# A change to a kernel

A Trainium2 kernel in Tile. Each change is traced through the code before it is run; then its result is given, and at the end why.

## The inputs

From the reference program:

~~~python
D_MODEL = 1024
BATCH = 1
SEQ = 512
DEPTH = 1
DEC_BATCH = 8
DEC_SEQ = 8
PAST_LEN = 4096
PAGE_SIZE = 128
N_MEM = 256
CONV_WIDTH = 3
D_CONV = D_MODEL
RWKV_HEAD = 64
RWKV_HEADS = D_MODEL // RWKV_HEAD
D_RWKV = RWKV_HEADS * RWKV_HEAD
DECAY_LORA = 64
ICL_LORA = 64
MEM_HEADS = 4
MEM_HEAD_DIM = D_MODEL // MEM_HEADS
D_MEM = MEM_HEADS * MEM_HEAD_DIM
N_BRANCH = 3
D_SHIFT = 3 * D_RWKV + DECAY_LORA + ICL_LORA
D_IN = 4 * D_CONV + D_SHIFT + D_RWKV + 2 * D_MEM + N_BRANCH * D_MODEL
NORM_EPS = 1e-6
GN_EPS = RWKV_HEAD * 1e-5
kernel_name = 'hybrid_shortconv_rwkv7_memxattn_step'
_first_inputs = setup_inputs
_narrow_inputs = setup_inputs
~~~

The reference program's inputs, by name, type and shape:

~~~text
x_prompt: float32 [1, 512, 1024]
x_sample: float32 [8, 8, 1024]
mem_prompt: float32 [1, 256, 1024]
cache_mem_k: float32 [1, 8, 256, 4, 256]
cache_mem_v: float32 [1, 8, 256, 4, 256]
state_conv: float32 [1, 8, 2, 1024]
state_shift: float32 [1, 8, 3200]
state_wkv: float32 [1, 8, 16, 64, 64]
norm_in: float32 [1, 1024]
w_in: float32 [1, 1024, 13440]
conv_w: float32 [1, 3, 1024]
conv_b: float32 [1, 1024]
shift_mu: float32 [1, 3200]
decay_w0: float32 [1, 1024]
decay_up: float32 [1, 64, 1024]
icl_a0: float32 [1, 1024]
icl_up: float32 [1, 64, 1024]
k_k: float32 [1, 1024]
k_a: float32 [1, 1024]
r_k: float32 [1, 16, 64]
ln_x_g: float32 [1, 1024]
ln_x_b: float32 [1, 1024]
norm_mem: float32 [1, 1024]
w_mem_kv: float32 [1, 1024, 2048]
w_branch: float32 [1, 3, 1024, 1024]
w_out: float32 [1, 1024, 1024]
norm_final: float32 [1024]
~~~

## The kernel

This version passes the check below. Parts that the changes do not touch are left out, as marked.

~~~python
from contextlib import ExitStack
import numpy as np
import concourse.bass as bass
import concourse.tile as tile
from concourse import mybir
from concourse._compat import with_exitstack
F32 = mybir.dt.float32
F32R = mybir.dt.float32r
AF = mybir.ActivationFunctionType
ALU = mybir.AluOpType
AX = mybir.AxisListType
PSUM = bass.MemoryType.PSUM
DRAM = bass.MemoryType.DRAM
TICK = [0]
KBUF = (7, 9)
KB = 2
WARM = 12
XS = (2, 3, 5, 6)
AH = 3
LK = 1
XL2 = 4
MLAG = 51
XLAG = 19
CB = 2
MANUAL = {mybir.EngineType.PE}
T = 576
HT = 288
CD = float(np.exp(-0.5))
PCOL = {}
# ... lines 30 to 35 left out
NPAR = _n
CCOL = {}
# ... lines 38 to 41 left out
NCONST = _n
WH, WB, WC, WG, WP, WGR, WQ, WGM, WM = 0, 8, 16, 24, 32, 57, 65, 73, (81, 89, 97)
def v3(t):
    return t.rearrange("p (h t) -> p h t", h=2)
def pr(t):
    return v3(t)[:, :, 0:256]
def sm(t):
    return v3(t)[:, :, 256:288]
def cs(c):
    return slice(c * 64, c * 64 + 64)
def c9(t):
    return t.rearrange("p (c t) -> p c t", t=64)
def f2(t, c):
    return t[:, c].rearrange("p n t -> p (n t)")
PARTS = ((slice(0, 256), 256), (slice(256, 576), 320))
@with_exitstack
def hybrid_step(ctx, tc, x_nat, x_t, mem_t, w_in, w_br, w_mk, w_mv, w_o, kc, vc, swkv,
# ... lines 59 to 61 left out
    V, S, G, TE, DMA = (nc.vector, nc.scalar, nc.gpsimd, nc.tensor, nc.sync)
    def tt(e, out, a, b, op):
        e.tensor_tensor(out=out, in0=a, in1=b, op=op)
    def stt(out, a, s, b, op0, op1):
        V.scalar_tensor_tensor(out=out, in0=a, scalar=s, in1=b, op0=op0, op1=op1)
    def act(out, in_, f=AF.Copy, **k):
        S.activation(out, in_, f, **k)
    ctx.enter_context(tc.manual_schedule(engines=MANUAL))
    cst = ctx.enter_context(tc.tile_pool(name="cst", bufs=1))
    wp = ctx.enter_context(tc.tile_pool(name="wp", bufs=2))
    keep = ctx.enter_context(tc.tile_pool(name="keep", bufs=1))
    drp = ctx.enter_context(tc.tile_pool(name="drp", bufs=2, space=DRAM))
    pm = ctx.enter_context(tc.tile_pool(name="pm", bufs=2, space=PSUM))
    psd = ctx.enter_context(tc.tile_pool(name="psd", bufs=2, space=PSUM))
    pch = ctx.enter_context(tc.tile_pool(name="pch", bufs=1, space=PSUM))
    NC1 = CCOL["init"][0]
    idt = cst.tile([128, 128], F32, name="idt")
    NX = NC1 - 128
    con = cst.tile([128, NX + 200 + 128 + T // 2], F32, name="con", tag="cx")
    par = cst.tile([128, NPAR], F32, name="par")
    DMA.dma_start(out=par, in_=par_d)
    def cc(n):
        a, b = CCOL[n]
        return con[:, a - 128:b - 128]
    def pc(n, j):
        a = PCOL[n][0] + j
        return par[:, a:a + 1]
    def pcs(n):
        a, b = PCOL[n]
        return par[:, a:b]
# ... lines 92 to 94 left out
    nhalf = cst.tile([128, 16], F32, name="nhalf")
# ... lines 96 to 100 left out
    omm = cst.tile([128, 25], F32, name="omm")
    V.tensor_scalar(omm, pcs("mu"), -1.0, 1.0, op0=ALU.mult, op1=ALU.add)
    w0h = cst.tile([128, 16], F32, name="w0h")
    a, b = PCOL["w0"][0], PCOL["a0"][1]
    V.tensor_scalar(w0h, par[:, a:b], 0.5, None, op0=ALU.mult)
    kah = cst.tile([128, 16], F32, name="kah")
    V.tensor_scalar(kah[:, 0:8], pcs("k_a"), 0.5, None, op0=ALU.mult)
    V.tensor_scalar(kah[:, 8:16], pcs("k_a"), -0.5, 1.0, op0=ALU.mult, op1=ALU.add)
    cvo = cst.tile([128, 8, 18], F32, name="cvo")
    sho = cst.tile([128, 25, 9], F32, name="sho")
    xh = keep.tile([128, 8, T], F32R, name="xh", tag="s1")
    xl = keep.tile([128, 8, T], F32R, name="xl", tag="s2")
    def inv_rms(tr, ntok, half, pool, ones, lags, out):
        nt = (ntok + 127) // 128
        sq = pool.tile([128, ntok], F32, name="sq")
        for k in range(8):
            t = pool.tile([128, ntok], F32, name="xn", bufs=2)
            act(sq if k == 0 else t, tr[k], AF.Square)
            if k:
                tt(V, sq, sq, t, ALU.add)
        yield lags[0]
        z = psd.tile([128, 512], F32, name="s")
        ss = pool.tile([128, nt], F32, name="ss")
        rs = pool.tile([128, nt], F32, name="rs%d" % nt)
        for i in range(nt):
            n = min(128, ntok - i * 128)
            TE.matmul(z[0:n, i:i + 1], sq[:, i * 128:i * 128 + n], ones[:, 0:1], start=True, stop=True)
        nf = ntok // 128
        for q in (slice(0, nf), slice(nf, nt))[:1 + (nt > nf)]:
            n = 128 if q.start == 0 else ntok - nf * 128
            V.tensor_scalar(ss[0:n, q], z[0:n, q], 1.0 / 1024, 1e-6, op0=ALU.mult, op1=ALU.add)
            tt(G, rs[0:n, q], ss[0:n, q], nhalf[0:n, q], ALU.pow)
        dgs = []
        for i in range(nt):
            n = min(128, ntok - i * 128)
            dg = pool.tile([128, 128], F32, name="dg%d" % i)
# ... lines 137 to 139 left out
        bc = [pch.tile([128, 512], F32, name=n) for n in "co"[:ntok // half]]
        for i in range(nt):
            n = min(128, ntok - i * 128)
            t0 = i * 128
            while t0 < i * 128 + n:
                h = t0 // half
                t1 = min(i * 128 + n, (h + 1) * half)
                TE.matmul(bc[h][:, t0 - h * half:t1 - h * half], ones[0:n],
                          dgs[i][0:n, t0 - i * 128:t1 - i * 128], start=True, stop=True)
                t0 = t1
        out += [rs, bc]
    lw = [cst.tile([128, 1024], F32R, name="lw%d" % i) for i in range(2)]
    up, dn = slice(0, 64), slice(64, 128)
    def stacks(out, a, b):
        act(out[0][up], a[up])
        act(out[1][dn], a[dn])
        act(out[0][dn], b[dn])
        act(out[1][up], b[up])
    def lora_weights(pool):
        for i in range(2):
            cols = slice(512 * i, 512 * i + 512)
            a, b = (pool.tile([128, 512], F32, name="lt", bufs=4) for _ in range(2))
            DMA.dma_start(out=a, in_=lora_d[:, cols])
            DMA.dma_start(out=b[up], in_=lora_d[dn, cols])
            DMA.dma_start(out=b[dn], in_=lora_d[up, cols])
            stacks([w[:, cols] for w in lw], a, b)
            for o, q in ((0, dn), (1, up)):
                tt(V, lw[o][q, cols], b[q], lw[o][q, cols].bitcast(F32), ALU.subtract)
    lo_eng = [G]
    nload = [0]
    def wload(src, pool=wp, bufs=(3, 3)):
        out = []
        for i in range(2):
            w = pool.tile([128, 512], F32, name="w", bufs=bufs[0])
            DMA.dma_start(out=w, in_=src[:, i * 512:i * 512 + 512])
            h = pool.tile([128, 512], F32R, name="wh", bufs=bufs[1])
            l = pool.tile([128, 512], F32R, name="wl", bufs=bufs[1])
            act(h, w)
            tt(lo_eng[nload[0] % len(lo_eng)], l, w, h.bitcast(F32), ALU.subtract)
            nload[0] += 1
            out.append((h, l))
        return out
    def mm(src, rh=None, rl=None, n=HT, ps=None, parts=None):
# ... lines 183 to 186 left out
        if ps is None:
            ps = pm.tile([128, 2, 512], F32, name="m")
        for k in range(8):
            h, l = parts[k // 4]
            f = slice(k % 4 * 128, k % 4 * 128 + 128)
            for i, (a, b) in enumerate(((h, rh), (h, rl), (l, rh))):
                for hf in range(nh):
# ... lines 194 to 198 left out
    def m3(ps):
        return ps[:, :, 0:HT]
    class Lane:
        def __init__(self):
            self.q, self.cur, self.wait = [], None, 0
        def busy(self):
            return self.cur is not None or bool(self.q)
        def step(self):
            if self.wait > 0:
                self.wait -= 1
                return
            if self.cur is None:
                if not self.q:
                    return
                self.cur = self.q.pop(0)
            try:
                self.wait = next(self.cur) or 0
            except StopIteration:
                self.cur, self.wait = None, 0
    chain_lane, post_lane, prep_lane, inv_lane, mrg_lane = (Lane() for _ in range(5))
    lanes = [chain_lane, post_lane, mrg_lane, inv_lane, prep_lane]
    def drive(main):
        for _ in main:
            TICK[0] += 1
            for ln in lanes:
                ln.step()
    SLOTS = ("s3", "s3c", "s3d", "s3b")
    with tc.tile_pool(name="xi", bufs=1) as xi:
        mtr = xi.tile([128, 8, 256], F32, name="mtr")
        trs = [keep.tile([128, 2, T], F32, name="tr", tag=t) for t in SLOTS]
        tr = [trs[k // 2][:, k % 2, :] for k in range(8)]
        ones = xi.tile([128, 128], F32, name="ones")
        V.memset(ones, 1.0)
        mh = xi.tile([128, 8, 256], F32R, name="mh")
        ml = xi.tile([128, 8, 256], F32R, name="ml")
        def mem():
            for k in range(8):
                g = pc("norm_mem", k)
                act(mh[:, k, :], mtr[:, k, :], scale=g)
                stt(ml[:, k, :], mtr[:, k, :], g, mh[:, k, :].bitcast(F32), ALU.mult, ALU.subtract)
        mrs, xrs = [], []
        kst = keep.tile([128, 8, 256], F32, name="kst", tag="s4")
        bcs = xi.tile([128, 256], F32, name="bcs")
        def mem_rms():
            yield from inv_rms([mtr[:, k, :] for k in range(8)], 256, 256, xi, ones, (MLAG, 8), mrs)
            act(bcs, mrs[1][0][:, 0:256])
        def norm_x():
            yield from inv_rms(tr, T, HT, xi, ones, (XLAG, XL2), xrs)
            for k in range(8):
                xn = xi.tile([128, T], F32, name="xn", bufs=2)
                for h in range(2):
                    stt(v3(xn)[:, h], v3(tr[k])[:, h], pc("norm_in", k), xrs[1][h][:, 0:HT], ALU.mult, ALU.mult)
                act(xh[:, k, :], xn)
                tt(V, xl[:, k, :], xn, xh[:, k, :].bitcast(F32), ALU.subtract)
        def kout(j, ps):
            while not mrs:
                yield 0
            tt(V, kst[:, j, :], ps[:, j % 2, 0:256], bcs, ALU.mult)
            if j % 4 == 3:
                S.dma_start(out=o_mk[j - 3:j + 1].rearrange("j p m -> p j m"), in_=kst[:, j - 3:j + 1, :])
        def ahead(n):
            if n < 8:
                nxt.append(wload(w_mk[n].rearrange("p k f -> p (k f)"), xi, KBUF))
            elif n < 16:
                nxt.append(wload(w_mv[n - 8], xi, KBUF))
        nxt = []
        def load_x(j):
            for i in range(4):
                if XS[i] == j:
                    DMA.dma_start(out=trs[i], in_=x_t[:, 2 * i:2 * i + 2])
                    if i == 3:
                        prep_lane.q.append(norm_x())
        def kv():
            z = psd.tile([128, 512], F32, name="s")
            for _ in range(WARM):
                TE.matmul(z[:, 0:128], ones, ones, start=True, stop=True)
            DMA.dma_start(out=mtr[:, 0], in_=mem_t[:, 0])
            ahead(0)
# ... lines 277 to 283 left out
            for j in range(8):
                if j % 2 == 0:
                    ps = pm.tile([128, 2, 512], F32, name="m")
# ... lines 287 to 290 left out
            pv = [pm.tile([128, 2, 512], F32, name="m") for _ in range(2)]
            for k in range(8):
# ... lines 293 to 300 left out
                for q in range(4):
                    t, n = (q // 2, q % 2) if k == 7 else (q % 2, q // 2)
                    h, l = parts[n]
                    ts = slice(t * 128, t * 128 + 128)
                    for i, (a, b) in enumerate(((mh, h), (mh, l), (ml, h))):
                        TE.matmul(pv[t][:, n, :], a[:, k, ts], b,
                                  start=(k == 0 and i == 0), stop=(k == 7 and i == 2))
                    yield
            for t in range(2):
                st = xi.tile([128, 1024], F32, name="vst")
# ... lines 311 to 317 left out
    def slots(tag, n):
        t = keep.tile([128, n, T], F32, name="t" + tag, tag=tag)
        return [t[:, j, :] for j in range(n)]
    yc = sum((slots(t, 2) for t in SLOTS[:3]), [])
    orw = slots("s4", 7)
    el = ctx.enter_context(tc.tile_pool(name="el", bufs=1, reuse_waits="tile"))
    def etile(tag, dt=F32, **k):
        return el.tile([128, T], dt, name="e" + tag, tag=tag, **k)
    QT = ("r", "k", "A", "B", "C", "D", "E1", "F")
    qt = []
    def queries():
        for j in range(8):
            ps = yield from mm(w_in[WQ + j])
            t = etile(QT[j])
            act(v3(t), m3(ps), scale=1.0 / 16)
            qt.append(t)
            yield "tile"
    with ExitStack() as rctx:
        shf = rctx.enter_context(tc.tile_pool(name="shf", bufs=1, reuse_waits="tile"))
        rw = rctx.enter_context(tc.tile_pool(name="rw", bufs=2, reuse_waits="tile"))
        cvp = rctx.enter_context(tc.tile_pool(name="cvp", bufs=1, reuse_waits="tile"))
        def shift(ps, idx, out, flat=True):
            E = shf.tile([128, 513 + 72], F32, name="E", tag="E")
# ... lines 341 to 343 left out
            act(E[:, 1:513].rearrange("p (h t) -> p h t", h=2), ps[:, :, 0:256], scale=mu)
            act(Es[:, :, 0:1], shp[:, idx, :].unsqueeze(2), scale=mu)
            for hf in range(2):
                act(Es[:, 4 * hf:4 * hf + 4, 1:9],
# ... lines 348 to 352 left out
            if flat:
                out = c9(out)
                stt(out[:, 0:8].rearrange("p (h c) t -> p h (c t)", h=2), ps[:, :, 0:256], om,
                    E[:, 0:512].rearrange("p (h t) -> p h t", h=2), ALU.mult, ALU.add)
            for hf in range(2):
                if not flat:
                    stt(out[:, 4 * hf:4 * hf + 4], c9(ps[:, hf, 0:256]), om,
                        c9(E[:, 256 * hf:256 * hf + 256]), ALU.mult, ALU.add)
                stt(out[:, 8, 32 * hf:32 + 32 * hf].rearrange("p (b t) -> p b t", t=8),
                    ps[:, hf, 256:288].rearrange("p (b t) -> p b t", t=8), om,
                    Es[:, 4 * hf:4 * hf + 4, 0:8], ALU.mult, ALU.add)
        def conv(j):
            U = cvp.tile([128, 514 + 80], F32, name="U")
# ... lines 366 to 369 left out
            c = cvp.tile([128, T], F32, name="c")
# ... lines 371 to 384 left out
            def up(i):
                return U[:, i:i + 512].rearrange("p (h t) -> p h t", h=2)
            def us(i, hf):
                return Us[:, 4 * hf:4 * hf + 4, i:i + 8]
            def ys(hf):
                return v3(y)[:, hf, 256:288].rearrange("p (b t) -> p b t", t=8)
# ... lines 391 to 394 left out
            for i in (1, 2):
                stt(pr(y), up(i), w[i], pr(y), ALU.mult, ALU.add)
                for hf in range(2):
                    stt(ys(hf), us(i, hf), w[i], ys(hf), ALU.mult, ALU.add)
            yield "tile"
            ps = yield from mm(w_in[WB + j])
# ... lines 401 to 403 left out
            th = cvp.tile([128, T], F32, name="c")
            act(v3(th), m3(ps), AF.Tanh, scale=0.5)
            stt(v3(th), v3(th), 1.0, m3(ps), ALU.add, ALU.mult)
            tt(G, y, y, th, ALU.mult)
            yield "tile"
        lxt = keep.tile([128, 2, T], F32R, name="lx", tag="s3b")
        lx = [lxt[:, i, :] for i in range(2)]
        xlo = [keep.tile([128, T], F32R, name="xlo", tag="s4b"),
               rw.tile([128, T], F32R, name="xlo1", bufs=1)]
        blkr = rw.tile([128, 128], F32R, name="blkr", bufs=1)
        def lora():
            act(blkr, cc("blk"))
            ps = yield from mm(w_in[WP + 24])
            lor, swp = etile("A"), etile("B")
            shift(ps, 24, lor)
            act(lor[up], lor[up], AF.Tanh)
            S.dma_start(out=swp[dn], in_=lor[up])
            S.dma_start(out=swp[up], in_=lor[dn])
            stacks(lx, lor, swp)
            for o, (a, b) in enumerate(((lor, swp), (swp, lor))):
                tt(V, xlo[o][up], a[up], lx[o][up].bitcast(F32), ALU.subtract)
                tt(V, xlo[o][dn], b[dn], lx[o][dn].bitcast(F32), ALU.subtract)
        sb = rw.tile([128, 2, 128], F32, name="sb", bufs=1)
        G.memset(sb, 0.0)
        zini = rw.tile([108, 352], F32, name="zini", bufs=1)
        S.dma_start(out=zini, in_=const_d[0:108, NC1:NC1 + 352])
        osb = []
        for i in range(2):
            t = rw.tile([128, 5, 2, 64], F32, name="osb%d" % i, bufs=1)
            G.memset(t[64:128, 4], 0.0)
            osb.append(t)
        sel8 = cc("sel").unsqueeze(2).to_broadcast([128, 8, 64])
        def stile():
            return psd.tile([128, 512], F32, name="s")
# ... lines 438 to 442 left out
        HOPU = 7
        HOP = 7
        READY = 80
        def proj(p, i):
            ps = yield from mm(w_in[WP + 8 * i + p])
            if i < 2:
                t = etile("rk"[i])
                shift(ps, 8 * i + p, t)
            else:
                t = fvas[p]
                shift(ps, 8 * i + p, t[:, :, 0, :], flat=False)
            got[p, i] = t
        got, fvas = {}, {}
        def prep(p):
            r, k = got[p, 0], got[p, 1]
            fs = slice(p * 128, p * 128 + 128)
            A = etile("A")
            B = etile("B")
            C = etile("C")
            D = etile("D")
            E1 = etile("E1")
            F = etile("F")
            R = etile("R")
            for o, t in ((0, A), (1, B)):
                for hs, n in PARTS:
                    z = stile()
                    TE.matmul(z[:, :n], lw[o][:, fs], lx[o][:, hs], start=True, stop=False)
                    TE.matmul(z[:, :n], lw[o][:, fs], xlo[o][:, hs], start=False, stop=True)
                    act(t[:, hs], z[:, :n], AF.Tanh, scale=0.5, bias=w0h[:, 8 * o + p:8 * o + p + 1])
                yield 5
            act(R, k, AF.Square, scale=pc("k_k", p))
            V.tensor_scalar(A, A, 1.0, None, op0=ALU.add)
            V.tensor_tensor_scan(out=D, data0=rst, data1=A, initial=0.0, op0=ALU.mult, op1=ALU.add)
            yield 5
            tt(V, A, D, A, ALU.subtract)
            act(C, D, AF.Exp, scale=-CD / 2)
            yield 3
            act(D, D, AF.Exp, scale=CD / 2)
            act(F, k, scale=pc("k_k", p))
            act(E1, B, AF.Identity, scale=kah[:, p:p + 1], bias=kah[:, 8 + p:9 + p])
            yield 3
            tt(V, E1, E1, k, ALU.mult)
            act(A, A, AF.Exp, scale=-CD / 2)
            z = stile()
            for c in range(9):
                TE.matmul(z[64:128, 2 * c:2 * c + 2], R[:, cs(c)], cc("blk")[:, 0:128:64], start=True, stop=True)
            rn = rw.tile([128, 9, 2], F32, name="rn", bufs=3)
            rn2 = rn[64:128].rearrange("p c h -> p (c h)")
            V.tensor_scalar(rn2, z[64:128, 0:18], 2.0, 2e-12, op0=ALU.mult, op1=ALU.add)
            V.reciprocal(rn2, rn2)
            yield 5
            while moved[0] < p - 1 or done[0] < p - 1:
                yield 0
            fkb = rw.tile([128, 9, 2, 64], F32, name="fkb", bufs=2)
            fva = fvas[p] = rw.tile([128, 9, 3, 64], F32, name="fva", bufs=2)
            tt(V, fkb[:, :, 0, :], c9(E1), c9(D), ALU.mult)
            tt(G, fva[:, :, 2, :], c9(r), c9(C), ALU.mult)
            tt(V, fva[:, :, 1, :], c9(F), c9(A), ALU.mult)
            tt(V, F, F, D, ALU.mult)
            stt(fkb[:, :, 1, :], c9(B), 1.0, c9(F), ALU.add, ALU.mult)
            pcl = rw.tile([128, 16], F32, name="pcl")
            G.tensor_copy(pcl[:, 0:8], C[:, 0:512].rearrange("p (c t) -> p c t", t=64)[:, :, 63])
            G.tensor_copy(pcl[:, 8:16], C[:, 512:576].rearrange("p (c t) -> p c t", t=8)[:, :, 7])
            yield 8
            def ar(c):
                return fva[:, c, 1:3, :].rearrange("p n t -> p (n t)")
            msk = rw.tile([128, 2, 9, 128], F32, name="msk")
            hr = [slice(64 * h, 64 * h + 64) for h in range(2)]
            for g in range(2):
                zs = [stile(), stile()]
                for i in range(4):
                    c = 4 * g + i
                    for h in range(2):
                        TE.matmul(zs[h][:, i * 128:i * 128 + 128], f2(fkb, c)[hr[h]], ar(c)[hr[h]],
                                  start=True, stop=True)
                for h in range(2):
                    tt(V, msk[:, h, 4 * g:4 * g + 4, :], zs[h].rearrange("p (c t) -> p c t", c=4),
                       cc("mgp").unsqueeze(1).to_broadcast([128, 4, 128]), ALU.mult)
                yield 6
            fks = f2(fkb, 8)
            zs = [stile(), stile()]
            for h in range(2):
                TE.matmul(zs[h][:, 0:128], fks[hr[h]], ar(8)[hr[h]], start=True, stop=True)
            for h in range(2):
                tt(V, msk[:, h, 8, :], zs[h][:, 0:128], cc("mgs"), ALU.mult)
            for h in range(2):
                for e, a in ((V, 0), (G, 64)):
                    mh_ = msk[64:128, h, :, a:a + 64]
                    tt(e, mh_, mh_, rn[64:128, :, h:h + 1].to_broadcast([64, 9, 64]), ALU.mult)
            scr = drp.tile([36, 32, 32], F32, name="scr")
            sco = drp.tile([36, 33, 32], F32, name="sco")
            mu_ = msk.rearrange("p h c t -> p (h c) t")
            for bl in range(2):
                q0 = 64 + 32 * bl
                S.dma_start(out=scr[18 * bl:18 * bl + 18].rearrange("u s t -> s u t"),
                            in_=mu_[q0:q0 + 32, :, 32 * bl:32 * bl + 32])
            while inv_lane.busy():
                yield 0
            nin = rw.tile([108, 32, 32], F32, name="nin", bufs=1)
            for q in range(3):
                S.dma_start(out=nin[36 * q:36 * q + 36], in_=scr)
            want[0] = p + 1
            inv_lane.q.append(invert(p, msk, mu_, nin, sco, fkb, fva, pcl, rn))
            while (p, 2) not in got:
                yield 0
            stt(E1, E1, pc("r_k", p), r, ALU.mult, ALU.mult)
            eh, el_ = etile("R", F32R), etile("A", F32R)
# ... lines 550 to 552 left out
            if p == 7:
                orw.extend(slots("s4b", 1))
            for hs, n in PARTS:
                z = stile()
                TE.matmul(z[:, :n], blkr, eh[:, hs], start=True, stop=False)
                TE.matmul(z[:, :n], blkr, el_[:, hs], start=False, stop=True)
                h = int(n > 256)
                tt(V, pr(orw[p])[:, h].rearrange("p (c t) -> p c t", t=64),
# ... lines 561 to 565 left out
        def invert(p, msk, mu_, nin, sco, fkb, fva, pcl, rn):
            yield 28
            zp = pch.tile([128, 512], F32, name="c")
            Z = zp[0:108, 0:352].rearrange("p (m k) -> p m k", k=32)
            tmp = rw.tile([108, 11 * 32], F32, name="tmp", bufs=1)
            act(zp[0:108, 0:352], zini)
            for j in range(31):
                nm, nk = j // 3 + 1, 31 - j
                tv = tmp[:, 0:nm * nk].rearrange("p (m k) -> p m k", k=nk)
                tt(V, tv, Z[:, 0:nm, j:j + 1].to_broadcast([108, nm, nk]),
                   nin[:, j:j + 1, j + 1:32].to_broadcast([108, nm, nk]), ALU.mult)
                tt(V, Z[:, 0:nm, j + 1:32], Z[:, 0:nm, j + 1:32], tv, ALU.subtract)
                yield 0
# ... lines 579 to 583 left out
            for bl in range(2):
                q0 = 64 + 32 * bl
                S.dma_start(out=mu_[q0:q0 + 32, :, 32 * bl:32 * bl + 32],
                              in_=sco[18 * bl:18 * bl + 18, 0:32, :].rearrange("u s t -> s u t"))
            mrg_lane.q.append(merge(p, msk, fkb, fva, pcl, rn, TICK[0] + READY))
        def merge(p, msk, fkb, fva, pcl, rn, ready):
            fks = f2(fkb, 8)
            chk = [None] * 9
            vu = [None] * 9
            def move(g):
                z = stile()
                for i in range(4):
                    TE.transpose(z[:, i * 128:i * 128 + 128], f2(fkb, 4 * g + i), ident)
                t = rw.tile([128, 4, 128], F32, name="chk%d" % g, bufs=1)
                chunk_rows(t, z.rearrange("p (c t) -> p c t", c=4), slice(4 * g, 4 * g + 4))
                chk[4 * g:4 * g + 4] = [t[:, i, :] for i in range(4)]
                yield 5
                z = stile()
                for i in range(4):
                    TE.transpose(z[:, i * 128:i * 128 + 128],
                                 fva[:, 4 * g + i, 0:2, :].rearrange("p n t -> p (n t)"), ident)
                t = rw.tile([128, 4, 128], F32, name="vu%d" % g, bufs=1)
                act(t, z.rearrange("p (c t) -> p c t", c=4))
                vut[g] = t
                vu[4 * g:4 * g + 4] = [t[:, i, :] for i in range(4)]
            def chunk_rows(out, z, cl):
                act(out[0:64], z[0:64])
                n = cl.stop - cl.start
                tt(V, out[64:128].rearrange("p c (h t) -> p c h t", h=2),
                   z[64:128].rearrange("p c (h t) -> p c h t", h=2),
                   rn[64:128, cl, :].unsqueeze(3).to_broadcast([64, n, 2, 64]), ALU.mult)
            def wy(cl):
                n = len(cl)
                za, zw = stile(), stile()
                for i, c in enumerate(cl):
                    for h in range(2):
                        hs = slice(h * 64, h * 64 + 64)
                        TE.matmul(za[64:128, i * 128 + h * 64:i * 128 + h * 64 + 64], msk[0:64, h, c, 0:64],
                                  vu[c][0:64, hs], start=True, stop=True)
                        TE.matmul(zw[64 * h:64 * h + 64, i * 64:i * 64 + 64], vu[c][64:128, hs],
                                  msk[64:128, h, c, 0:64], start=True, stop=True)
                yt = el.tile([128, n, 128], F32, name="yt", tag="v", bufs=2)
                act(yt[64:128], za[64:128, 0:128 * n].rearrange("p (c t) -> p c t", c=n))
                if n == 4:
                    V.tensor_copy(fva[:, cl[0]:cl[0] + 4, 1, :], zw[:, 0:256].rearrange("p (c t) -> p c t", t=64))
                else:
                    V.tensor_copy(rws[:, 0, :], zw[:, 0:64])
                yield 5
                z = stile()
                for i, c in enumerate(cl):
                    for h in range(2):
                        hs = slice(h * 64, h * 64 + 64)
                        TE.matmul(z[64:128, i * 128 + h * 64:i * 128 + h * 64 + 64], msk[64:128, h, c, 0:64],
                                  yt[64:128, i, hs], start=True, stop=True)
                act(vut[cl[0] // 4][64:128], z[64:128, 0:128 * n].rearrange("p (c t) -> p c t", c=n))
                for c in cl:
                    ys[c] = True
            ys = [None] * 9
            vut = [None] * 3
            rws = rw.tile([128, 2, 64], F32, name="rws", bufs=1)
            while prog[0] < 9 * (p - 1) + 4 or (p, 2) not in got:
                yield 0
            yield from move(0)
            while TICK[0] < ready:
                yield 0
            t1 = el.tile([128, 16, 32], F32, name="t1", tag="v", bufs=2)
            for h in range(2):
                V.transpose(t1[64:96, 8 * h:8 * h + 8, :], msk[64:96, h, 0:8, 0:32])
            yield 4
            z = stile()
            for u in range(16):
                h, c = u // 8, u % 8
                TE.matmul(z[96:128, u * 32:u * 32 + 32], msk[64:96, h, c, 32:64], t1[64:96, u, :],
                          start=True, stop=True)
            act(t1[96:128], z[96:128].rearrange("p (u t) -> p u t", u=16))
            yield 5
            z = stile()
            for u in range(16):
                h, c = u // 8, u % 8
                TE.matmul(z[64:96, u * 32:u * 32 + 32], t1[96:128, u, :], msk[96:128, h, c, 32:64],
                          start=True, stop=True)
            for h in range(2):
                V.tensor_copy(msk[64:96, h, 0:8, 32:64],
                              z[64:96, h * 256:h * 256 + 256].rearrange("p (u t) -> p u t", u=8))
            yield 7
            yield from wy([0, 1, 2, 3])
            chain_lane.q.append(chain(p, msk, fva, chk, vu, ys, rws, pcl))
            while prog[0] < 9 * (p - 1) + 8:
                yield 0
            yield from move(1)
            yield 5
            yield from wy([4, 5, 6, 7])
            while snew[0] < p:
                yield 0
            z = stile()
            TE.transpose(z[:, 0:128], fks, ident)
            TE.transpose(z[:, 128:256], fva[:, 8, 0:2, :].rearrange("p n t -> p (n t)"), ident)
            t = rw.tile([128, 2, 128], F32, name="chs", bufs=1)
            z = z[:, 0:256].rearrange("p (c t) -> p c t", c=2)
            chunk_rows(t[:, 0:1], z[:, 0:1], slice(8, 9))
            act(t[:, 1], z[:, 1])
            G.tensor_copy(rws[:, 1, :], fva[:, 8, 2, :])
            chk[8] = t[:, 0, :]
            vu[8] = t[:, 1, :]
            vut[2] = t[:, 1:2]
            yield 6
            yield from wy([8])
            moved[0] = p + 1
        def chain(p, msk, fva, chk, vu, ys, rws, pcl):
            zsb = rw.tile([128, 2, 64], F32, name="zsb", bufs=1)
            def sample_s0():
                z = stile()
                z3 = z[:, 0:128].rearrange("p (n t) -> p n t", n=2)
                for b in range(8):
                    for h in range(2):
                        rows = slice(64 * h, 64 * h + 64)
                        TE.matmul(z3[rows, :, 8 * b:8 * b + 8], S0[rows, cs(b)], rws[rows, :, 8 * b:8 * b + 8],
                                  start=True, stop=True)
                act(zsb, z3)
            ob = osb[p % 2]
            for c in range(9):
                while ys[c] is None:
                    yield 0
                if c == 4:
                    while snew[0] < p:
                        yield 0
                    S0 = rw.tile([128, 512], F32, name="S0", bufs=1)
# ... lines 711 to 718 left out
                if c == g0:
                    po = pch.tile([128, 512], F32, name="o")
                cols = slice((c - g0) * 128, (c - g0) * 128 + 128)
                if c:
                    TE.matmul(po[:, cols], wr.rearrange("p n t -> p (n t)"), cur, start=(c == g0),
                              stop=False, skip_group_check=True)
                    tt(V, vu[c][64:128], po[0:64, cols], vu[c][64:128], ALU.add)
                if 0 < c < 8:
                    act(nxt, cur, scale=pcl[:, c:c + 1])
                yield HOPU
                last = c == 8 or c % 2 == 1
                if last:
                    n = c + 1 - g0
                    for i in range(n):
                        for h in range(2):
                            TE.matmul(po[64:128, i * 128 + h * 64:i * 128 + h * 64 + 64], msk[:, h, g0 + i, 64:128],
                                      vu[g0 + i][:, h * 64:h * 64 + 64], start=False,
                                      stop=(c == 8 and h == 1), skip_group_check=True)
                if c < 8:
                    ps = po[:, 256 + (c - g0) * 128:384 + (c - g0) * 128]
                    TE.matmul(ps, chk[c], vu[c], start=(c == 0), stop=(c % 2 == 1), skip_group_check=True)
                    for h in range(2):
                        rows = slice(64 * h, 64 * h + 64)
                        d = nxt[rows, h * 64:h * 64 + 64]
                        b = ps[rows, h * 64:h * 64 + 64]
                        if c:
                            stt(d, b, pcl[rows, c:c + 1], d, ALU.mult, ALU.add)
                        else:
                            V.tensor_scalar(d, b, pcl[rows, c:c + 1], None, op0=ALU.mult)
# ... lines 748 to 752 left out
            for h in range(2):
                rows = slice(64 * h, 64 * h + 64)
                S.dma_start(out=o_wp[p, rows, :], in_=sb[rows, 0, h * 64:h * 64 + 64])
            done[0] = p + 1
            post_lane.q.append(post(p, S0, vu[8], chk[8], pcl))
        def post(p, S0, vu8, chk8, pcl):
            ms = [rw.tile([128, 8, 64], F32, name="mb", tag="mb", bufs=1),
                  el.tile([128, 8, 64], F32, name="mb1", tag="v", bufs=2)]
            for h in range(2):
                tt(G, ms[h], vu8[:, h * 64:h * 64 + 64].unsqueeze(1).to_broadcast([128, 8, 64]), sel8, ALU.mult)
            yield 17
            z = stile()
            for h in range(2):
                TE.matmul(z[64 * h:64 * h + 64], chk8[:, h * 64:h * 64 + 64], ms[h].rearrange("p b v -> p (b v)"),
                          start=True, stop=True)
            tt(V, S0, z, S0, ALU.add)
            snew[0] = p + 1
            tt(G, S0.rearrange("p (b v) -> p b v", b=8), S0.rearrange("p (b v) -> p b v", b=8),
               pcl[:, 8:16].unsqueeze(2).to_broadcast([128, 8, 64]), ALU.mult)
            S.dma_start(out=o_ws[p], in_=S0)
            ob = osb[p % 2]
            of = ob.rearrange("p c h v -> p (c h) v")
            st = rw.tile([128, 3, 10], F32, name="st", bufs=1)
            V.tensor_reduce(st[:, 0, :], of, axis=AX.X, op=ALU.add)
            V.tensor_scalar(st[:, 0, :], st[:, 0, :], 1.0 / 64, None, op0=ALU.mult)
            tt(G, of, of, st[:, 0, :].unsqueeze(2).to_broadcast([128, 10, 64]), ALU.subtract)
            yield 1
            sq = rw.tile([128, 10, 64], F32, name="sq", tag="mb", bufs=1)
            act(sq, of, AF.Square)
            V.tensor_reduce(st[:, 1, :], sq, axis=AX.X, op=ALU.add)
            G.tensor_scalar(st[:, 1, :], st[:, 1, :], 1.0 / 64, 64e-5, op0=ALU.mult, op1=ALU.add)
            tt(G, st[:, 2, :], st[:, 1, :], nhalf[:, 0:10], ALU.pow)
            yield 12
            tt(G, of, of, st[:, 2, :].unsqueeze(2).to_broadcast([128, 10, 64]), ALU.mult)
            yield 15
            sq2 = ob.rearrange("p c h v -> p c (h v)")
            z = stile()
            for i in range(4):
                TE.transpose(z[:, i * 128:i * 128 + 128], sq2[:, i, :], ident)
            gn = shf.tile([128, T], F32, name="gn", tag="E")
            act(pr(gn), z.rearrange("p (h t) -> p h t", h=2), AF.Identity, scale=pc("ln_g", p), bias=pc("ln_b", p))
            z = stile()
            TE.transpose(z[:, 0:128], sq2[:, 4, :], ident)
            act(sm(gn), z[:, 0:64].rearrange("p (h t) -> p h t", h=2), AF.Identity, scale=pc("ln_g", p), bias=pc("ln_b", p))
            tt(G, orw[p], orw[p], gn, ALU.add)
        def rwkv_main():
            yield from lora()
            n = [0, 0]
            def filler():
                for j in range(8):
                    while j >= 6 and want[0] < 8:
                        yield
                        yield "tile"
                    yield from conv(j)
                yield from queries()
            cg = filler()
            more = True
            while True:
                p = n[0] // 2
                if n[1] in fvas:
# ... lines 813 to 819 left out
                elif more:
                    more = False
                    for x in cg:
                        if x == "tile":
                            more = True
                            break
                        yield
# ... lines 827 to 831 left out
    S.dma_start(out=o_conv, in_=cvo)
    S.dma_start(out=o_shift, in_=sho)
    late = ctx.enter_context(tc.tile_pool(name="late", bufs=1, reuse_waits="tile"))
    acc = late.tile([128, 8, T], F32, name="acc")
    def split(ys):
        yh = late.tile([128, 8, T], F32R, name="yh", tag="yh")
        yl = late.tile([128, 8, T], F32R, name="yl", tag="yl")
        for k in range(8):
            act(yh[:, k, :], ys[k])
            tt(V, yl[:, k, :], ys[k], yh[:, k, :].bitcast(F32), ALU.subtract)
        return yh, yl
    def branch(i, yh, yl, first=False, merged=None):
        for j in range(8):
# ... lines 845 to 848 left out
            if first:
                stt(v3(acc[:, j, :]), v3(th), 1.0, m3(ps), ALU.add, ALU.mult)
                continue
            stt(v3(th), v3(th), 1.0, m3(ps), ALU.add, ALU.mult)
            if merged is None:
                tt(G, acc[:, j, :], acc[:, j, :], th, ALU.add)
            else:
                mgh, mgl = merged
                tt(G, th, acc[:, j, :], th, ALU.add)
                act(mgh[j], th, scale=0.5)
                stt(mgl[:, j, :], th, 0.5, mgh[j].bitcast(F32), ALU.mult, ALU.subtract)
    parts = split(yc)
    kvt = []
    def load_kv(h, tag):
        t = keep.tile([128, 2, 2, 256], F32, name="kv", tag=tag)
        DMA.dma_start(out=t[:, 0], in_=o_mk[2 * h:2 * h + 2].rearrange("j p m -> p j m"))
        DMA.dma_start(out=t[:, 1], in_=o_mv[:, h * 256:h * 256 + 256].rearrange("(i p) f -> p i f", p=128))
        kvt.append(t)
    for h in range(3):
        load_kv(h, SLOTS[h])
    kvl = keep.tile([128, 2, 2, 256], F32R, name="kvl", tag=SLOTS[3])
    def stile():
        return psd.tile([128, 512], F32, name="s")
    with ExitStack() as actx:
        wk = actx.enter_context(tc.tile_pool(name="wk", bufs=2, reuse_waits="tile"))
        def softmax(z):
            mx = wk.tile([128, 2, 2], F32, name="mx")
            zz = z.rearrange("p (i m) -> p i m", i=2)
            V.tensor_reduce(mx[:, 0, :], zz, axis=AX.X, op=ALU.max, negate=True)
            pe = el.tile([128, 2, 256], F32, name="pe", tag="R")
            for i in range(2):
                act(pe[:, i, :], zz[:, i, :], AF.Exp, bias=mx[:, 0, i:i + 1], accum_out=mx[:, 1, i:i + 1])
            rc = wk.tile([128, 2], F32, name="rc")
            V.reciprocal(rc, mx[:, 1, :])
            tt(G, pe, pe, rc.unsqueeze(2).to_broadcast([128, 2, 256]), ALU.mult)
            return pe
        turn = [0]
        def halves(hi, lo, x):
            act(hi, x)
            tt(V, lo, x, hi.bitcast(F32), ALU.subtract)
        ql = cst.tile([128, 2, 512], F32R, name="ql", tag="cx")
# ... lines 890 to 892 left out
        def split_qk(h):
            for d in range(2):
                halves(qh[:, d].rearrange("p (h t) -> p h t", h=2), ql[:, d].rearrange("p (h t) -> p h t", h=2),
                       pr(qt[2 * h + d]))
            halves(kh, kvl[:, 0], kvt[h][:, 0])
        def three(out, terms):
            n = 3 * len(terms)
            for i, (a, b) in enumerate((x, y) for (xh_, xl_), (yh_, yl_) in terms
                                       for x, y in ((xh_, yh_), (xh_, yl_), (xl_, yh_))):
                TE.matmul(out, a, b, start=(i == 0), stop=(i == n - 1))
        def attend_prompt():
# ... lines 904 to 906 left out
            for h in range(4):
# ... lines 908 to 911 left out
                ph = wk.tile([128, 2, 4, 128], F32R, name="ph", bufs=1)
                pl = wk.tile([128, 2, 4, 128], F32R, name="pl", bufs=1)
                for g in range(2):
                    z = stile()
                    for i in range(2):
                        t = g * 256 + i * 128
# ... lines 918 to 924 left out
                    yield 22
                    z = stile()
                    for i in range(2):
                        for mt in range(2):
# ... lines 929 to 931 left out
                    z = z.rearrange("p (m i t) -> p m i t", m=2, i=2)
                    gs = slice(2 * g, 2 * g + 2)
                    act(ph[:, :, gs, :], z)
                    tt(V, pl[:, :, gs, :], z, ph[:, :, gs, :].bitcast(F32), ALU.subtract)
# ... lines 936 to 938 left out
                for d in range(2):
                    z = stile()
                    fs = slice(d * 128, d * 128 + 128)
                    three(z, [((vh[:, mt, fs], vl[:, mt, fs]),
                               (ph[:, mt].rearrange("p i t -> p (i t)"), pl[:, mt].rearrange("p i t -> p (i t)")))
# ... lines 944 to 946 left out
        qb = wk.tile([128, 8, 8, 32], F32, name="qb", bufs=1)
# ... lines 948 to 953 left out
        def attend_sample():
            def cache(src):
                t = wk.tile([128, 1024], F32, name="kb", bufs=KB)
                DMA.dma_start(out=t, in_=src)
                return t
            nxt = [cache(kc[0, 0]), cache(kc[0, 1])]
            yield 41
            zs = pch.tile([128, 512], F32, name="c")
            for n in range(16):
# ... lines 963 to 966 left out
                for b in range(4):
                    TE.matmul(zs[32 * b:32 * b + 32, g * 256:g * 256 + 256], qb[:, j, 4 * g + b, :],
                              kb[:, b, :], start=(j == 0), stop=(j == 7))
                yield 9
# ... lines 971 to 973 left out
            turn[0] = 1
            pe = softmax(zs)
            yield 13
            z = stile()
            for g in range(2):
                for mt in range(2):
# ... lines 980 to 991 left out
            zo = pch.tile([128, 512], F32, name="o")
# ... lines 993 to 1006 left out
            so = el.tile([128, 2, 2, 128], F32, name="so", tag="R")
            act(so.rearrange("p g d f -> p (g d f)"), zo)
            yield 6
            z = stile()
            for g in range(2):
                for d in range(2):
# ... lines 1013 to 1018 left out
        def first():
            yield from branch(0, *parts, first=True)
            while chain_lane.busy() or post_lane.busy():
                yield
        drive(first())
    def gate(w, ys):
        for j in range(8):
            ps = yield from mm(w_in[w + j])
            th = etile("v", bufs=2)
            act(v3(th), m3(ps), AF.Tanh, scale=0.5)
            stt(v3(th), v3(th), 1.0, m3(ps), ALU.add, ALU.mult)
            stt(ys[j], th, 0.5, ys[j], ALU.mult, ALU.mult)
    drive(gate(WGM, qt))
# ... lines 1032 to 1034 left out
    fin = ctx.enter_context(tc.tile_pool(name="fin", bufs=1, reuse_waits="tile"))
    mgl = fin.tile([128, 8, T], F32R, name="mgl")
# ... lines 1037 to 1039 left out
    def wout(n, lag):
        def place(pool, *parts):
            r = []
            for tag, m in parts:
                t = pool.tile([128, m, 512], F32R, name="wo" + tag, tag=tag)
                r += [t[:, i, :] for i in range(m)]
            return r
# ... lines 1047 to 1051 left out
        for k in range(8):
            w = wp.tile([128, 512], F32, name="w", bufs=3)
# ... lines 1054 to 1061 left out
    res = keep.tile([128, 4, 1024], F32, name="res", tag="s1")
    DMA.dma_start(out=res, in_=x_nat[0:512, :].rearrange("(i p) f -> p i f", p=128))
    re2 = keep.tile([128, 4, 1024], F32, name="re2", tag="s2")
# ... lines 1065 to 1067 left out
    fs_ = fin.tile([128, 5, 5], F32, name="fs_")
    for hf in range(2):
        h, l = wo[hf]
        for i in range(5):
# ... lines 1072 to 1076 left out
            for q, (c0, c1) in enumerate(((0, 256), (256, 512)) if last else ((0, 512),)):
                ps = pm.tile([128, 2, 512], F32, name="m")
                for k in range(8):
                    for m, (a, b) in enumerate(((mgh[k], h), (mgh[k], l), (mgl[:, k, :], h))):
                        TE.matmul(ps[0:n, 0, 0:c1 - c0], a[:, i * 128:i * 128 + n], b[k][:, c0:c1],
                                  start=(k == 0 and m == 0), stop=(k == 7 and m == 2))
                hs = slice(hf * 512 + c0, hf * 512 + c1)
                tt(V, y[:, hs], ps[0:n, 0, 0:c1 - c0], y[:, hs], ALU.add)
                act(ot[:, hs], y[:, hs], AF.Square, scale=1.0 / 32, accum_out=f[:, hf + q:hf + q + 1])
                if hf:
                    tt(V, y[:, hs], y[:, hs], nfb[0:n, hs], ALU.mult)
                else:
                    V.tensor_scalar(f[:, 0:1], f[:, 0:1], 1e-6, None, op0=ALU.add)
                    tt(G, y[:, hs], y[:, hs], nfb[0:n, hs], ALU.mult)
            if hf:
                if last:
                    tt(G, f[:, 0:1], f[:, 0:1], f[:, 1:2], ALU.add)
                tt(G, f[:, 3:4], f[:, 0:1], f[:, hf + q:hf + q + 1], ALU.add)
                tt(G, f[:, 4:5], f[:, 3:4], nhalf[0:n, 0:1], ALU.pow)
# ... lines 1096 to 1101 left out
    def put(n, a):
        lo, hi = CCOL[n]
        c[:a.shape[0], lo:hi] = a.reshape(a.shape[0], -1)
    put("ident", np.eye(128, dtype=np.float32))
    s, t = np.meshgrid(np.arange(64), np.arange(64), indexing="ij")
    for n, same in (("mgp", np.ones((64, 64), bool)), ("mgs", (s // 8) == (t // 8))):
# ... lines 1108 to 1119 left out
def _tok(xp_, xs_):
    p = xp_.reshape(2, 256, -1)
    s = xs_.reshape(2, 32, -1)
    return np.concatenate([p, s], axis=1).reshape(T, -1)
def _feat(a, k):
    a = a.reshape(a.shape[:-1] + (k, 128))
    return np.moveaxis(np.moveaxis(a, -1, 0), -1, 1)
def kernel(**inputs):
    import concourse.bacc as bacc
    from concourse.bass_utils import run_bass_kernel_spmd
    I = {k: np.asarray(v) for k, v in inputs.items()}
    xt = _tok(I["x_prompt"], I["x_sample"])
    mem = I["mem_prompt"][0]
    def tiles(w):
        n = w.shape[1] // 128
        return w.reshape(8, 128, n, 128).transpose(2, 1, 0, 3)
# ... lines 1136 to 1160 left out
    for n in arrays:
        arrays[n] = np.ascontiguousarray(arrays[n])
        args.append(nc.dram_tensor(n + "_in", arrays[n].shape, mybir.dt.from_np(arrays[n].dtype), kind="ExternalInput").ap())
    for n, s in outs.items():
        args.append(nc.dram_tensor(n, s, F32, kind="ExternalOutput").ap())
# ... lines 1166 to 1168 left out
    R = {n: np.asarray(r[n]).reshape(s) for n, s in outs.items()}
# ... lines 1170 to 1185 left out
~~~

## The check

Each version is built for the chip and then run in the instruction-level simulator with its race detector on. The run must end, and the outputs must be finite and agree with the reference within bounds. A version can fail by a data race, a semaphore race, a deadlock, NaN or inf, wrong values, a read of memory that it has not written, or a refusal by the build. The simulator fills memory that was never written with NaN and refuses most reads of bytes that still belong to an earlier tile. Tile gives a tile its slot at its first write; tiles of one tag take their slots in the order in which the code first writes them, while other ready work may be reordered; a deadlock over slots is found when the kernel is built.

## Change 1, to the kernel above

~~~diff
--- before.py
+++ after.py
@@ -485,10 +485,14 @@
             act(A, A, AF.Exp, scale=-CD / 2)
             z = stile()
             for c in range(9):
-                TE.matmul(z[64:128, 2 * c:2 * c + 2], R[:, cs(c)], cc("blk")[:, 0:128:64], start=True, stop=True)
+                q = 64 * (c % 2)
+                TE.matmul(z[q:q + 64, 2 * c:2 * c + 2], R[:, cs(c)], cc("blk")[:, 0:128:64], start=True, stop=True)
             rn = rw.tile([128, 9, 2], F32, name="rn", bufs=3)
             rn2 = rn[64:128].rearrange("p c h -> p (c h)")
-            V.tensor_scalar(rn2, z[64:128, 0:18], 2.0, 2e-12, op0=ALU.mult, op1=ALU.add)
+            zc = z[:, 0:18].rearrange("p (c h) -> p c h", h=2)
+            for q in range(2):
+                V.tensor_scalar(rn[64:128, q:9:2, :], zc[64 * q:64 * q + 64, q:9:2, :], 2.0, 2e-12,
+                                op0=ALU.mult, op1=ALU.add)
             V.reciprocal(rn2, rn2)
             yield 5
             while moved[0] < p - 1 or done[0] < p - 1:
@@ -520,11 +524,11 @@
                        cc("mgp").unsqueeze(1).to_broadcast([128, 4, 128]), ALU.mult)
                 yield 6
             fks = f2(fkb, 8)
-            zs = [stile(), stile()]
+            z = stile()
             for h in range(2):
-                TE.matmul(zs[h][:, 0:128], fks[hr[h]], ar(8)[hr[h]], start=True, stop=True)
-            for h in range(2):
-                tt(V, msk[:, h, 8, :], zs[h][:, 0:128], cc("mgs"), ALU.mult)
+                TE.matmul(z[:, h * 128:h * 128 + 128], fks[hr[h]], ar(8)[hr[h]], start=True, stop=True)
+            tt(V, msk[:, :, 8, :], z[:, 0:256].rearrange("p (h t) -> p h t", h=2),
+               cc("mgs").unsqueeze(1).to_broadcast([128, 2, 128]), ALU.mult)
             for h in range(2):
                 for e, a in ((V, 0), (G, 64)):
                     mh_ = msk[64:128, h, :, a:a + 64]
@@ -615,15 +619,17 @@
             def wy(cl):
                 n = len(cl)
                 za, zw = stile(), stile()
+                hr = [slice(64 * h, 64 * h + 64) for h in range(2)]
+                def heads(z, h):
+                    return z[hr[h], 0:64 * n].rearrange("p (c t) -> p c t", c=n)
                 for i, c in enumerate(cl):
+                    ts = slice(i * 64, i * 64 + 64)
                     for h in range(2):
-                        hs = slice(h * 64, h * 64 + 64)
-                        TE.matmul(za[64:128, i * 128 + h * 64:i * 128 + h * 64 + 64], msk[0:64, h, c, 0:64],
-                                  vu[c][0:64, hs], start=True, stop=True)
-                        TE.matmul(zw[64 * h:64 * h + 64, i * 64:i * 64 + 64], vu[c][64:128, hs],
-                                  msk[64:128, h, c, 0:64], start=True, stop=True)
+                        TE.matmul(za[hr[h], ts], msk[0:64, h, c, 0:64], vu[c][0:64, hr[h]], start=True, stop=True)
+                        TE.matmul(zw[hr[h], ts], vu[c][64:128, hr[h]], msk[64:128, h, c, 0:64], start=True, stop=True)
                 yt = el.tile([128, n, 128], F32, name="yt", tag="v", bufs=2)
-                act(yt[64:128], za[64:128, 0:128 * n].rearrange("p (c t) -> p c t", c=n))
+                for h in range(2):
+                    act(yt[64:128, :, hr[h]], heads(za, h))
                 if n == 4:
                     V.tensor_copy(fva[:, cl[0]:cl[0] + 4, 1, :], zw[:, 0:256].rearrange("p (c t) -> p c t", t=64))
                 else:
@@ -632,10 +638,10 @@
                 z = stile()
                 for i, c in enumerate(cl):
                     for h in range(2):
-                        hs = slice(h * 64, h * 64 + 64)
-                        TE.matmul(z[64:128, i * 128 + h * 64:i * 128 + h * 64 + 64], msk[64:128, h, c, 0:64],
-                                  yt[64:128, i, hs], start=True, stop=True)
-                act(vut[cl[0] // 4][64:128], z[64:128, 0:128 * n].rearrange("p (c t) -> p c t", c=n))
+                        TE.matmul(z[hr[h], i * 64:i * 64 + 64], msk[64:128, h, c, 0:64],
+                                  yt[64:128, i, hr[h]], start=True, stop=True)
+                for h in range(2):
+                    act(vut[cl[0] // 4][64:128, :, hr[h]], heads(z, h))
                 for c in cl:
                     ys[c] = True
             ys = [None] * 9
@@ -651,20 +657,22 @@
                 V.transpose(t1[64:96, 8 * h:8 * h + 8, :], msk[64:96, h, 0:8, 0:32])
             yield 4
             z = stile()
+            def group(u):
+                q, n = 32 * (u % 4), 32 * (u // 4)
+                return z[q:q + 32, n:n + 32]
             for u in range(16):
                 h, c = u // 8, u % 8
-                TE.matmul(z[96:128, u * 32:u * 32 + 32], msk[64:96, h, c, 32:64], t1[64:96, u, :],
-                          start=True, stop=True)
-            act(t1[96:128], z[96:128].rearrange("p (u t) -> p u t", u=16))
+                TE.matmul(group(u), msk[64:96, h, c, 32:64], t1[64:96, u, :], start=True, stop=True)
+            for q in range(4):
+                act(t1[96:128, q:16:4, :], z[32 * q:32 * q + 32, 0:128].rearrange("p (n t) -> p n t", n=4))
             yield 5
             z = stile()
             for u in range(16):
                 h, c = u // 8, u % 8
-                TE.matmul(z[64:96, u * 32:u * 32 + 32], t1[96:128, u, :], msk[96:128, h, c, 32:64],
-                          start=True, stop=True)
-            for h in range(2):
-                V.tensor_copy(msk[64:96, h, 0:8, 32:64],
-                              z[64:96, h * 256:h * 256 + 256].rearrange("p (u t) -> p u t", u=8))
+                TE.matmul(group(u), t1[96:128, u, :], msk[96:128, h, c, 32:64], start=True, stop=True)
+            for q in range(4):
+                V.tensor_copy(msk[64:96, :, q:8:4, 32:64],
+                              z[32 * q:32 * q + 32, 0:128].rearrange("p (h n t) -> p h n t", h=2, n=2))
             yield 7
             yield from wy([0, 1, 2, 3])
             chain_lane.q.append(chain(p, msk, fva, chk, vu, ys, rws, pcl))
~~~

### Trace

1. The hunks in order.
- Hunk 1 (`prep`, norm): the nine matmuls alternate between partition halves of `z` (pool `psd`, tag `s`, one bank). `rn[64:128]` is filled by two strided `tensor_scalar` ops.
- Hunk 2 (`prep`, chunk 8): two `stile()` tiles become one `z`, with the heads at columns 0:128 and 128:256. One `tt` with a broadcast `cc("mgs")` writes `msk[:, :, 8, :]`.
- Hunk 3 (`wy`, first half): `za` is laid out by head on partition halves, `zw` keeps its layout, and `yt` (tag `v`) is written by two `act` calls.
- Hunk 4 (`wy`, second half): `z` gets the same layout, and `vut[...]` is written by two `act` calls.
- Hunk 5 (`merge`): `group(u)` spreads sixteen 32×32 outputs over four quadrants, with four `act` calls into `t1` and four `tensor_copy` calls into `msk`.

2. Hunk 1, indices. c=0 writes `z[0:64, 0:2]`, c=1 `z[64:128, 2:4]`, c=4 `z[0:64, 8:10]`, c=8 `z[0:64, 16:18]`. Does the read touch the cells nobody wrote? q=0 reads `zc[0:64, 0:9:2, :]`, chunks 0, 2, 4, 6, 8, shape [64,5,2]. q=1 reads `zc[64:128, 1:9:2, :]`, chunks 1, 3, 5, 7, shape [64,4,2]. Both match their writers. Together they fill all nine chunks of `rn[64:128]` before `V.reciprocal(rn2, rn2)`.

3. Hunk 1, array tiles. `R[:, cs(c)]` and `cc("blk")[:, 0:128:64]` span 128 partitions from 0, so all nine matmuls use the same rows and differ only in column tile. The Trainium skill, "PSUM — Partial Sum Buffer", allows different column tiles to write one bank at once on disjoint partitions. It forbids different row tiles from accessing one bank at once, leaves that synchronisation to software, and reports a collision error or wrong sums when two row tiles write one bank × quadrant. Every matmul has `start=True, stop=True`, which clears bits and leaves data in place. For q=0 the op has a single tensor input, PSUM partitions 0:64, and its output starts at SBUF partition 64, a quadrant boundary. Hunk 1 is sound on indices and banks.

4. Hunk 2, operands. `hr = [slice(64 * h, 64 * h + 64) for h in range(2)]`. For h=0 the matmul takes `fks[0:64]` and `ar(8)[0:64]` and writes `z[:, 0:128]`. For h=1 it takes `fks[64:128]` and `ar(8)[64:128]` and writes `z[:, 128:256]`. The Trainium skill, "TensorE: Matmul & The Clock Gate", says the row position of a tile comes from the start partition of the operands, and that matmuls in distinct row groups run concurrently, starting a few nanoseconds apart. So h=0 is the row tile at 0 and h=1 the row tile at 64.

5. Hunk 2, banks. `stile()` returns `psd.tile([128, 512], F32, name="s")`: 512 × 4 = 2048 bytes a partition, one bank. Columns 0:128 are bytes 0 to 511 and columns 128:256 are bytes 512 to 1023 of that same bank. `fks` has 128 columns, so both outputs cover partitions 0 to 127, all four quadrants. The removed line `zs = [stile(), stile()]` gave each row tile its own live tile and so its own bank. The loop above it, `TE.matmul(zs[h][:, i * 128:i * 128 + 128], f2(fkb, c)[hr[h]], ...)`, still does.

6. Does anything order the two matmuls? They are neighbours on TensorE, with no `yield` and no other instruction between them. The first waits for the slot of `z`. The operands `fkb` and `fva[:, :, 1:3]` were written before `yield 8`, and chunks 0 to 7 of them have already been consumed by the loop over g. The second matmul writes columns disjoint from the first and has no input produced after it. Tile's bank tracking serialises two different engines; two TensorE writes get queue order only. In-order start and finish does not stop the two write streams of 128 columns from overlapping. This is two row tiles writing one bank × quadrant with nothing between them, and it is first met in `prep(0)` on any schedule.

7. Hunk 2, the reader. `msk[:, :, 8, :]` is [128,2,128]. `z[:, 0:256]` rearranged with h=2 is [128,2,128], and the broadcast of `cc("mgs")` matches. There is one PSUM input and one SBUF input on VectorE, both starting at partition 0. The values would equal the old ones if the writes landed cleanly.

8. Hunk 3. All `za` matmuls take operands from partitions 0:64 (`msk[0:64, ...]`, `vu[c][0:64, hr[h]]`), and all `zw` matmuls take them from 64:128. The two row tiles write two different tiles, from `za, zw = stile(), stile()`, which fill both slots of `bufs=2`. For n=4, i=0, h=0 writes `za[0:64, 0:64]` and i=3, h=1 writes `za[64:128, 192:256]`. `heads(za, h)` reads `[hr[h], 0:256]` as [64,4,64] into `yt[64:128, :, hr[h]]`. For n=1 it reads columns 0:64, all written. The two `act` calls cover every column of `yt[64:128]`.

9. Hunk 4. The operands `msk[64:128, h, c, 0:64]` and `yt[64:128, i, hr[h]]` are one row tile, and the heads differ by column tile. `vut[0]` is [128,4,128] and `vut[2] = t[:, 1:2]` is [128,1,128], so the slices are [64,4,64] and [64,1,64], equal to `heads(z, h)`. The earlier readers of `vu[c][64:128]` are the `zw` matmuls, which Tile tracks as write after read.

10. Hunk 5, first stage. u=0 writes `z[0:32, 0:32]`, u=5 `z[32:64, 32:64]`, u=15 `z[96:128, 96:128]`. Hence u = q + 4n, and `t1[96:128, q:16:4, :]` lists u = q, q+4, q+8, q+12 for n = 0 to 3, in agreement. All operands start at partition 64, a single row tile.

11. Hunk 5, second stage. Does `group` still point at the first tile? It reads `z` from the scope of `merge` at call time, and the second `z = stile()` rebinds it before the loop, so the new tile is written. With u = 8h + c and c = q + 4n', the block index u // 4 is 2h + n'. That is the order of `"p (h n t) -> p h n t"` and of `msk[64:96, :, q:8:4, 32:64]`, shape [32,2,2,32]. For u=13: h=1, c=5, q=1, block 3. All operands start at partition 96.

12. Space and slots. No tile grows, and hunk 2 uses one `s` tile fewer. Parts of `prep`, `invert` and `chain` are left out, and none of them lies between the two matmuls of hunk 2.

13. Weighing. Hunks 1, 3, 4 and 5 keep one row tile per bank and read only written cells. The single fault is in hunk 2: row tiles 0 and 64 write the same bank back to back, in `prep(0)`, before any `merge` code runs. Wrong sums would only follow from that collision, so the forecast is a PSUM bank conflict reported as a data race. A refusal at build time is a less likely form of the same fault.

Verdict before the run: it fails with a data race (chance of passing: 10 in 100).

### Result

The version failed with a data race.

~~~text
PsumBankConflict: PSUM bank conflict (core 0): PE WRITE(s_1325) and the earlier PE WRITE(s_1325) both use PSUM bank 4, partitions 0-31, and nothing orders them: the earlier instruction is PE instruction #605 and engine PE is only synchronized with PE instructions through #589. PSUM collision: two Tensor Engine matmuls from different row tiles (stationary operands at SBUF partitions 0 and 64, tiling mode 64x128) write the same PSUM bank quadrant (partitions 0-127 and 0-127) without ordering. The PE array runs different row tiles of one tiling mode concurrently; on trn2 this is NRT error 1004 (PSUM_COLLISION) at 4 or more fp32 columns per matmul and silently wrong sums at 1-2 columns.
Prior Instruction I-1326 :  PE Matmult wait:S[DVE_49]>=133 out=[dt.float32@s_1325_set:[[512, 128], [1, 128]]] in=[dt.float32@fva_1218_set+1600:[[1728, 64], [1, 128]], dt.float32@fkb_1217_set+1024:[[1152, 64], [1, 128]]] start_tensor_calc=True stop_tensor_calc=True tile_size=(64, 128) tile_position=(0, 0) 
Current Instruction I-1327 :  PE Matmult out=[dt.float32@s_1325_set+128:[[512, 128], [1, 128]]] in=[dt.float32@fva_1218_set+112192:[[1728, 64], [1, 128]], dt.float32@fkb_1217_set+74752:[[1152, 64], [1, 128]]] start_tensor_calc=True stop_tensor_calc=True tile_size=(64, 128) tile_position=(64, 0)  update:S[PE_49]+=16
~~~

## Trying a fix

Steps 4 to 6 found it: I-1326 (`tile_position=(0, 0)`) and I-1327 (`(64, 0)`, output `+128`) are the two chunk-8 matmuls of `prep` into s_1325, bank 4. A repair must order them; a read between them does so and keeps one tile.

~~~diff
--- before.py
+++ after.py
@@ -527,7 +527,6 @@
             z = stile()
             for h in range(2):
-                TE.matmul(z[:, h * 128:h * 128 + 128], fks[hr[h]], ar(8)[hr[h]], start=True, stop=True)
-            tt(V, msk[:, :, 8, :], z[:, 0:256].rearrange("p (h t) -> p h t", h=2),
-               cc("mgs").unsqueeze(1).to_broadcast([128, 2, 128]), ALU.mult)
+                TE.matmul(z[:, 0:128], fks[hr[h]], ar(8)[hr[h]], start=True, stop=True)
+                tt(V, msk[:, h, 8, :], z[:, 0:128], cc("mgs"), ALU.mult)
             for h in range(2):
                 for e, a in ((V, 0), (G, 64)):
~~~

Both heads now use `z[:, 0:128]`, so the second matmul must wait for VectorE's read of the first head, which itself waited for the first matmul. Row tiles 0 and 64 are thereby ordered, and the single `s` slot is kept. The added PE wait closes no cycle, since the read needs nothing later. A fault in the unrun `merge` or `wy` hunks could still show, though their banks and shapes check out. Chance of passing: 86 in 100.

The patched version passed the check.

The run confirms that the reported conflict is gone and that nothing else fails in the simulator; the patched version was not run on a chip. The patch cures the fault by a real wait: the second head's matmul overwrites columns that VectorE must first have read. It keeps the saved `s` tile but gives up the single `tt` over both heads and any overlap of the two matmuls. Ordering was not the only possible repair, as the try had it: two tiles in separate banks, as in the code before the change, need no order between the two matmuls.

## Why change 1 failed

The deciding rule comes from the Trainium skill, "PSUM — Partial Sum Buffer": different row tiles must not write one bank × quadrant at once, and queue order does not keep them apart. Before the change, `zs = [stile(), stile()]` protected these matmuls by giving each row tile its own bank. A chip would likely be harmed too (not run): that page reports error 1004 from four fp32 columns per matmul, and these write 128.

The trace in hindsight. Steps 4 to 6 decided the case and hold: two row tiles, one bank, and no wait on the second matmul. The result settles the doubt in step 13: the build accepted the kernel and the simulator reported the conflict. The patched version keeps the changes to the norm matmuls, `wy` and `merge`, and its pass supports steps 2, 3 and 8 to 11 in the simulator only.

To carry over. When a change merges the outputs of several matmuls into one PSUM tile, compare the start partitions of their operands: if they differ, the matmuls are different row tiles, and in one tiling mode disjoint columns of one bank on the same quadrants do not make them safe without a wait or an explicit drain between them.
